# Pacing of the first expert-weight loads during list building, and the time at which the residual rows are loaded in the expert phase

A Trainium2 kernel in raw Bass, reviewed for correctness before it was run.

## The reference

~~~python
import math
import jax, jax.numpy as jnp
from jax import lax
import numpy as np
D_MODEL = 1024
BATCH = 1
SEQ = 1024
DEPTH = 1
DEC_BATCH = 8
DEC_SEQ = 8
PAST_LEN = 8192
PAGE_SIZE = 128
D_MIX = D_MODEL
D_A = D_MIX // 2
D_B = D_MIX - D_A
HEAD_DIM = 128
N_HEADS_A = D_A // HEAD_DIM
CONV_W = 4
CHUNK = 64
POOL_WINDOWS = (2, 4, 8, 16)
N_POOL_GROUPS = len(POOL_WINDOWS)
POOL_GROUP_DIM = D_B // N_POOL_GROUPS
POOL_BUF = max(POOL_WINDOWS) - 1
N_EXPERT_GROUPS = 4
EXPERTS_PER_GROUP = 8
TOP_K_FINE = 2
D_EXPERT = D_MODEL // 4
ALPHA = (2.0 * DEPTH) ** 0.25
BETA_INIT = (8.0 * DEPTH) ** -0.25
LN_EPS = 1e-5
RMS_EPS = 1e-6
L2_EPS = 1e-6
COL_Q = 0
COL_K = D_A
COL_V = 2 * D_A
COL_Z = 3 * D_A
COL_B = 4 * D_A
COL_A = 4 * D_A + N_HEADS_A
COL_P = 4 * D_A + 2 * N_HEADS_A
D_IN_PROJ = COL_P + D_B
kernel_name = "hymba_gdn_pool_hiermoe_deepnorm_step"
def layer_norm(x, g, b):
    xf = x.astype(jnp.float32)
    mu = jnp.mean(xf, -1, keepdims=True)
    var = jnp.mean(jnp.square(xf - mu), -1, keepdims=True)
    y = (xf - mu) * lax.rsqrt(var + LN_EPS) * g.astype(jnp.float32) + b.astype(jnp.float32)
    return y.astype(x.dtype)
def l2norm(x):
    return x * lax.rsqrt(jnp.sum(x * x, -1, keepdims=True) + L2_EPS)
def causal_conv(u, buf, w):
    L = u.shape[1]
    xp = jnp.concatenate([buf.astype(u.dtype), u], axis=1)
    y = sum(xp[:, j:j + L] * w[j] for j in range(CONV_W))
    return jax.nn.silu(y), xp[:, -(CONV_W - 1):]
def gated_delta_rule(q, k, v, g, beta, s0):
    B, L, H, DK = q.shape
    DV = v.shape[-1]
    pad = (-L) % CHUNK
    padt = lambda a: jnp.pad(a, [(0, 0), (0, pad)] + [(0, 0)] * (a.ndim - 2))
    q, k, v, g, beta = (padt(a) for a in (q, k, v, g, beta))
    n = (L + pad) // CHUNK
    def chunks(a):
        a = a.reshape((B, n, CHUNK) + a.shape[2:])
        return jnp.moveaxis(a, (1, 3), (0, 2))
    qc, kc, vc, gc, bc = (chunks(a) for a in (q, k, v, g, beta))
    gc = jnp.cumsum(gc, axis=-1)
    kb = kc * bc[..., None]
    vb = vc * bc[..., None]
    idx = jnp.arange(CHUNK)
    incl = idx[:, None] >= idx[None, :]
    strict = idx[:, None] > idx[None, :]
    diff = gc[..., :, None] - gc[..., None, :]
    decay = jnp.exp(jnp.where(incl, diff, -jnp.inf))
    a_strict = jnp.where(strict, jnp.einsum('nbhid,nbhjd->nbhij', kb, kc) * decay, 0.0)
    m = jnp.eye(CHUNK, dtype=jnp.float32) + a_strict
    rhs = jnp.concatenate([vb, kb * jnp.exp(gc)[..., None]], axis=-1)
    sol = lax.linalg.triangular_solve(m, rhs, left_side=True, lower=True, unit_diagonal=True)
    u_c = sol[..., :DV]
    w_c = sol[..., DV:]
    qk = jnp.einsum('nbhid,nbhjd->nbhij', qc, kc) * decay
    def step(S, xs):
        q_i, k_i, u_i, w_i, qk_i, g_i = xs
        v_new = u_i - jnp.einsum('bhcd,bhde->bhce', w_i, S)
        o = (jnp.einsum('bhcd,bhde->bhce', q_i * jnp.exp(g_i)[..., None], S)
             + jnp.einsum('bhij,bhje->bhie', qk_i, v_new))
        g_last = g_i[..., -1]
        S = (S * jnp.exp(g_last)[..., None, None]
             + jnp.einsum('bhcd,bhce->bhde', k_i * jnp.exp(g_last[..., None] - g_i)[..., None], v_new))
        return S, o
    s_fin, o = lax.scan(step, s0, (qc, kc, u_c, w_c, qk, gc))
    o = jnp.moveaxis(o, (0, 2), (1, 3)).reshape(B, n * CHUNK, H, DV)[:, :L]
    return o, s_fin
def gdn_mixer(proj, conv_buf, s0, conv_w, a_log, dt_bias, norm_w):
    B, L, _ = proj.shape
    qkv, conv_new = causal_conv(proj[..., COL_Q:COL_Q + 3 * D_A], conv_buf, conv_w)
    qkv = qkv.astype(jnp.float32).reshape(B, L, 3, N_HEADS_A, HEAD_DIM)
    q = l2norm(qkv[:, :, 0]) * (HEAD_DIM ** -0.5)
    k = l2norm(qkv[:, :, 1])
    v = qkv[:, :, 2]
    z = proj[..., COL_Z:COL_Z + D_A].astype(jnp.float32).reshape(B, L, N_HEADS_A, HEAD_DIM)
    beta = jax.nn.sigmoid(proj[..., COL_B:COL_B + N_HEADS_A].astype(jnp.float32))
    a = proj[..., COL_A:COL_A + N_HEADS_A].astype(jnp.float32)
    g = -jnp.exp(a_log.astype(jnp.float32)) * jax.nn.softplus(a + dt_bias.astype(jnp.float32))
    o, s_new = gated_delta_rule(q, k, v, g, beta, s0.astype(jnp.float32))
    o = o * lax.rsqrt(jnp.mean(o * o, -1, keepdims=True) + RMS_EPS) * norm_w.astype(jnp.float32)
    o = o * jax.nn.silu(z)
    return o.reshape(B, L, D_A).astype(proj.dtype), conv_new, s_new
def pool_mixer(u, buf, start, pool_w, pool_scale):
    B, L, _ = u.shape
    xp = jnp.concatenate([buf.astype(u.dtype), u], axis=1)
    c = jnp.cumsum(xp.astype(jnp.float32), axis=1)
    c = jnp.concatenate([jnp.zeros((B, 1, D_B), jnp.float32), c], axis=1)
    pos = start + jnp.arange(L)
    means = []
    for gi, w in enumerate(POOL_WINDOWS):
        sl = slice(gi * POOL_GROUP_DIM, (gi + 1) * POOL_GROUP_DIM)
        s = c[:, POOL_BUF + 1:POOL_BUF + 1 + L, sl] - c[:, POOL_BUF + 1 - w:POOL_BUF + 1 - w + L, sl]
        cnt = jnp.minimum(pos + 1, w).astype(jnp.float32)
        means.append(s / cnt[None, :, None])
    d = (jnp.concatenate(means, -1) - u.astype(jnp.float32)).astype(u.dtype)
    d = d.reshape(B, L, N_POOL_GROUPS, POOL_GROUP_DIM)
    y = jnp.einsum('blgc,gcd->blgd', d, pool_w).reshape(B, L, D_B) * pool_scale
    return y, xp[:, -POOL_BUF:]
def hier_moe(h, w_rg, b_rg, w_re, b_re, w_gate, w_up, w_down):
    B, L, _ = h.shape
    lg = (h @ w_rg).astype(jnp.float32) + b_rg.astype(jnp.float32)
    pg = jax.nn.softmax(lg, axis=-1)
    onehot_g = jax.nn.one_hot(jnp.argmax(lg, axis=-1), N_EXPERT_GROUPS, dtype=jnp.float32)
    pg_sel = jnp.sum(pg * onehot_g, -1)
    le = ((h @ w_re).astype(jnp.float32) + b_re.astype(jnp.float32)).reshape(
        B, L, N_EXPERT_GROUPS, EXPERTS_PER_GROUP)
    le_sel = jnp.einsum('blge,blg->ble', le, onehot_g)
    top_v, top_i = lax.top_k(le_sel, TOP_K_FINE)
    wk = jax.nn.softmax(top_v, axis=-1) * pg_sel[..., None]
    w_fine = jnp.einsum('blk,blke->ble', wk, jax.nn.one_hot(top_i, EXPERTS_PER_GROUP, dtype=jnp.float32))
    gate = (onehot_g[..., :, None] * w_fine[..., None, :]).astype(h.dtype)
    y = jnp.zeros_like(h)
    for gi in range(N_EXPERT_GROUPS):
        a = jnp.einsum('bld,edf->blef', h, w_gate[gi])
        b = jnp.einsum('bld,edf->blef', h, w_up[gi])
        act = jax.nn.silu(a) * b * gate[:, :, gi, :, None]
        y = y + jnp.einsum('blef,efd->bld', act, w_down[gi])
    return y
def decoder_layer(x, delta0, conv0, pool0, start, w_in, conv_w, a_log, dt_bias, gdn_norm_w,
                  pool_w, pool_scale, w_out, ln1_g, ln1_b, w_rg, b_rg, w_re, b_re,
                  w_gate, w_up, w_down, ln2_g, ln2_b):
    proj = x @ w_in
    ya, conv_new, delta_new = gdn_mixer(proj, conv0, delta0, conv_w, a_log, dt_bias, gdn_norm_w)
    yb, pool_new = pool_mixer(proj[..., COL_P:COL_P + D_B], pool0, start, pool_w, pool_scale)
    mix = jnp.concatenate([ya, yb], axis=-1) @ w_out
    h = layer_norm(ALPHA * x + mix, ln1_g, ln1_b)
    y = layer_norm(ALPHA * h + hier_moe(h, w_rg, b_rg, w_re, b_re, w_gate, w_up, w_down), ln2_g, ln2_b)
    return y, delta_new, conv_new, pool_new
def setup_inputs(seed: int = 0) -> dict:
    key = jax.random.key(seed)
    ks = jax.random.split(key, 24)
    nrm = lambda k, s, sc: jax.random.normal(k, s, jnp.float32) * sc
    G, E = N_EXPERT_GROUPS, EXPERTS_PER_GROUP
    dt = jnp.exp(jax.random.uniform(ks[6], (DEPTH, N_HEADS_A), minval=math.log(1e-3), maxval=math.log(1e-1)))
    return {
        "x_prompt": nrm(ks[0], (BATCH, SEQ, D_MODEL), 1.0),
        "x_sample": nrm(ks[1], (DEC_BATCH, DEC_SEQ, D_MODEL), 1.0),
        "state_delta": nrm(ks[2], (DEPTH, DEC_BATCH, N_HEADS_A, HEAD_DIM, HEAD_DIM), 0.5),
        "state_conv": nrm(ks[3], (DEPTH, DEC_BATCH, CONV_W - 1, 3 * D_A), 1.0),
        "state_pool": nrm(ks[4], (DEPTH, DEC_BATCH, POOL_BUF, D_B), 1.0),
        "w_in": nrm(ks[5], (DEPTH, D_MODEL, D_IN_PROJ), D_MODEL ** -0.5),
        "conv_w": nrm(ks[7], (DEPTH, CONV_W, 3 * D_A), CONV_W ** -0.5),
        "a_log": jnp.log(jax.random.uniform(ks[8], (DEPTH, N_HEADS_A), minval=1.0, maxval=16.0)),
        "dt_bias": dt + jnp.log(-jnp.expm1(-dt)),
        "gdn_norm_w": 1.0 + nrm(ks[9], (DEPTH, HEAD_DIM), 0.02),
        "pool_w": nrm(ks[10], (DEPTH, N_POOL_GROUPS, POOL_GROUP_DIM, POOL_GROUP_DIM), POOL_GROUP_DIM ** -0.5),
        "pool_scale": 1.0 + nrm(ks[11], (DEPTH, D_B), 0.02),
        "w_out": nrm(ks[12], (DEPTH, D_MIX, D_MODEL), BETA_INIT * D_MIX ** -0.5),
        "ln1_g": 1.0 + nrm(ks[13], (DEPTH, D_MODEL), 0.02),
        "ln1_b": nrm(ks[14], (DEPTH, D_MODEL), 0.02),
        "w_rg": nrm(ks[15], (DEPTH, D_MODEL, G), D_MODEL ** -0.5),
        "b_rg": nrm(ks[16], (DEPTH, G), 0.01),
        "w_re": nrm(ks[17], (DEPTH, D_MODEL, G * E), D_MODEL ** -0.5),
        "b_re": nrm(ks[18], (DEPTH, G * E), 0.01),
        "w_gate": nrm(ks[19], (DEPTH, G, E, D_MODEL, D_EXPERT), D_MODEL ** -0.5),
        "w_up": nrm(ks[20], (DEPTH, G, E, D_MODEL, D_EXPERT), D_MODEL ** -0.5),
        "w_down": nrm(ks[21], (DEPTH, G, E, D_EXPERT, D_MODEL), BETA_INIT * D_EXPERT ** -0.5),
        "ln2_g": 1.0 + nrm(ks[22], (DEPTH, D_MODEL), 0.02),
        "ln2_b": nrm(ks[23], (DEPTH, D_MODEL), 0.02),
    }
def reference(x_prompt, x_sample, state_delta, state_conv, state_pool, w_in, conv_w, a_log, dt_bias,
              gdn_norm_w, pool_w, pool_scale, w_out, ln1_g, ln1_b, w_rg, b_rg, w_re, b_re,
              w_gate, w_up, w_down, ln2_g, ln2_b):
    yp, ys = x_prompt, x_sample
    dp_l, cp_l, pp_l, ds_l, cs_l, ps_l = [], [], [], [], [], []
    for l in range(DEPTH):
        wts = (w_in[l], conv_w[l], a_log[l], dt_bias[l], gdn_norm_w[l], pool_w[l], pool_scale[l],
               w_out[l], ln1_g[l], ln1_b[l], w_rg[l], b_rg[l], w_re[l], b_re[l],
               w_gate[l], w_up[l], w_down[l], ln2_g[l], ln2_b[l])
        d0 = jnp.zeros((BATCH, N_HEADS_A, HEAD_DIM, HEAD_DIM), jnp.float32)
        c0 = jnp.zeros((BATCH, CONV_W - 1, 3 * D_A), x_prompt.dtype)
        p0 = jnp.zeros((BATCH, POOL_BUF, D_B), x_prompt.dtype)
        yp, dp, cp, pp = decoder_layer(yp, d0, c0, p0, 0, *wts)
        ys, ds, cs, ps = decoder_layer(ys, state_delta[l], state_conv[l], state_pool[l], PAST_LEN, *wts)
        dp_l.append(dp.astype(state_delta.dtype)); cp_l.append(cp.astype(state_conv.dtype))
        pp_l.append(pp.astype(state_pool.dtype)); ds_l.append(ds.astype(state_delta.dtype))
        cs_l.append(cs.astype(state_conv.dtype)); ps_l.append(ps.astype(state_pool.dtype))
    delta_prompt = jnp.stack(dp_l)
    conv_prompt = jnp.stack(cp_l)
    pool_prompt = jnp.stack(pp_l)
    delta_sample = jnp.stack(ds_l)
    conv_sample = jnp.stack(cs_l)
    pool_sample = jnp.stack(ps_l)
    return (yp, ys, delta_prompt, conv_prompt, pool_prompt, delta_sample, conv_sample, pool_sample)
_drawn_inputs = setup_inputs
def setup_inputs(seed=0):
    import zlib
    import numpy as np
    out = dict(_drawn_inputs(seed))
    spreads = {}
    factors = {'gdn_norm_w': 19.269,
     'pool_scale': 22.415,
     'b_rg': 20.809,
     'b_re': 15.648,
     'ln2_g': 22.529,
     'ln2_b': 23.184}
    for name, (base, spread) in spreads.items():
        noise = np.random.default_rng([zlib.crc32(name.encode()), seed]).standard_normal(out[name].shape)
        drawn = base * np.exp(spread * noise) if base else spread * noise
        out[name] = __import__('jax').numpy.asarray(drawn.astype(out[name].dtype))
    for name, factor in factors.items():
        out[name] = (out[name] * factor).astype(out[name].dtype)
    return out
~~~

## The kernel before

This version passed the check below.

Parts that the change does not touch are left out, as marked.

~~~python
from contextlib import ExitStack
import numpy as np
import concourse.bass as bass
from concourse import mybir
from concourse.bass import ds
F32 = mybir.dt.float32
I32 = mybir.dt.int32
ALU = mybir.AluOpType
ACT = mybir.ActivationFunctionType
AX = mybir.AxisListType
P = 128
D = 1024
KT = D // P
SEQ = 1024
NSEQ, DSEQ = 8, 8
NS = NSEQ * DSEQ
T = SEQ + NS
PT = SEQ // P
NT = PT + 1
TP = NT * P
H = 4
HD = 128
DA = H * HD
CW = 4
CH = CW - 1
NCONV = 3 * DA // P
G = 4
PH = 15
NCH = NCONV + H + G
COL_BA = 4 * DA
COL_POOL = COL_BA + 2 * H
EPG = 8
NE = G * EPG
FE = 256
ALPHA = 2.0 ** 0.25
LN_EPS, RMS_EPS, L2_EPS = 1e-5, 1e-6, 1e-6
TAIL = 16
NTAIL = TAIL + NS
SLOTS = TP
NLIST = NE + 1
MAXOV = 20
NTILES = NE + MAXOV
SKIP = 1 << 20
CSEG = CH + DSEQ
CRAW = CH + SEQ + NSEQ * CSEG
CFLAT = CRAW - CH
PSEG = PH + DSEQ
PRAW = PH + SEQ + NSEQ * PSEG
NEG = -1e30
CONST = {}
# ... lines 51 to 89 left out
def build(nc, cst_d, x_d, xs_d, sdelta_d, sconv_d, spool_d, w_in_d, conv_w_d, a_log_d, dt_d, gnw_d, pool_w_d,
          pscale_d, w_out_d, ln1g_d, ln1b_d, wrg_d, brg_d, wre_d, bre_d, wg_d, wu_d, wd_d, ln2g_d, ln2b_d,
          yp_o, ys_o, dp_o, cp_o, pp_o, dsm_o, cs_o, ps_o, yb_d, h_d, y2_d, tab_d):
    pe, dve, act, pool, sp = nc.tensor, nc.vector, nc.scalar, nc.gpsimd, nc.sync
    whole = ExitStack()
    def sb(name, shape, dt=F32, ctx=whole):
        return ctx.enter_context(nc.sbuf_tensor(name, shape, dt))
    def pb(name, shape, ctx):
        return ctx.enter_context(nc.psum_tensor(name, shape, F32))
    def phase(stack):
        mine = []
        def sem(name):
            mine.append(nc.alloc_semaphore(name))
# ... lines 103 to 119 left out
    with whole:
# ... lines 121 to 137 left out
        with ExitStack() as c1:
# ... lines 139 to 154 left out
            NX = 4
# ... lines 156 to 169 left out
            S = phase(c1)
# ... lines 171 to 193 left out
            with nc.Block() as block:
                @block.sync
                def _(e):
                    sp.dma_start(cst[:, :], cst_d).then_inc(cst_in, 16)
                    x_v = x_d[0].rearrange("(t p) d -> t p d", p=P)
                    def load_x(i):
                        for q in range(NX):
                            wait(e, x_turned[q % 2], 2 * i + q // 2 - 1)
                            sp.dma_start(xin[q], x_v[ds(NX * i + q, 1)].rearrange("a p d -> (a p) d")
                                         ).then_inc(x_in[q], 16)
                    turns(e, PT // NX, load_x)
# ... lines 205 to 210 left out
                    def load_columns(i):
                        for par in range(2):
                            block_of_columns(i, par, ds((2 * i + par) * P, P))
                    turns(e, NCONV // 2, load_columns)
                    for g in range(G):
# ... lines 216 to 232 left out
                def _(e):
# ... lines 234 to 262 left out
                    def conv_pair(i):
                        wait(e, conv_done, 2 * i)
                        for par in range(2):
                            conv_segments(par, ds(2 * i + par, 1))
                            conv_tail(i + 1, par, ds(2 * i + par, 1))
                    turns(e, NCONV // 2, conv_pair)
                    for g in range(G):
# ... lines 270 to 376 left out
                def _(e):
                    with e.Fori(0, PT // 2) as i:
                        e.wait_ge(x_turned[0], i + 1)
                        act.activation(xT[:, :, ds(2 * i * P, P)],
                                       pj[0][:, 0:D].rearrange("p (k t) -> p k t", t=P), ACT.Copy
                                       ).then_inc(xT_ready[0], 1)
# ... lines 383 to 394 left out
                    def conv_io(i):
                        for par in range(2):
# ... lines 397 to 403 left out
                            e.wait_ge(conv_done, 2 * i + par + 1)
                            c = ds(2 * i + par, 1)
                            act.activation(qkvT[:, c, 0:SEQ].rearrange("p a t -> p (a t)"), cv[:, 0:SEQ], ACT.Silu)
                            act.activation(qkvT[:, c, SEQ:T].rearrange("p a (s t) -> p (a s) t", t=DSEQ),
# ... lines 408 to 449 left out
                def _(e):
                    with e.Fori(0, PT // 2) as i:
                        e.wait_ge(x_turned[1], i + 1)
                        dve.tensor_copy(xT[:, :, ds((2 * i + 1) * P, P)],
                                        pj[1][:, 0:D].rearrange("p (k t) -> p k t", t=P)).then_inc(xT_ready[1], 1)
                    e.wait_ge(hist_turned, 2)
# ... lines 456 to 480 left out
                    def convolve(i):
                        for par in range(2):
# ... lines 483 to 486 left out
                            for j in range(CW):
                                w = ccol[:, ds(c, 1), NSEQ * CH + j:NSEQ * CH + j + 1].rearrange("p a b -> p (a b)")
                                out = cv[:, 0:CFLAT]
                                if j == 0:
# ... lines 491 to 529 left out
        with ExitStack() as c2:
# ... lines 531 to 553 left out
            DIAG = NSEQ * (NS + DSEQ)
# ... lines 555 to 560 left out
            S = phase(c2)
            LV = (2, 4, 8, 16, 32, 64)
            LV_S = (2, 4)
# ... lines 564 to 600 left out
            with nc.Block() as block:
                @block.sync
                def _(e):
                    def load_qk(t):
                        sp.dma_start(stage[:, 0:2 * H, :], qkvT[:, 0:2 * H, ds(t * P, P)]).then_inc(stage_in, 16)
                    def load_v(t):
                        sp.dma_start(stage[:, 2 * H:, :], qkvT[:, 2 * H:, ds(t * P, P)]).then_inc(stage_v_in, 16)
                    def load_yb(t):
                        sp.dma_start(ybt[:, :, :], yb_d[:, :, ds(t * P, P)].rearrange("g p t -> p g t")
                                     ).then_inc(yb_in, 16)
                    load_qk(0)
# ... lines 612 to 615 left out
                    def step(t, prepare, invert, apply, route):
# ... lines 617 to 628 left out
                        if invert and apply:
# ... lines 630 to 632 left out
                            if invert == "prompt":
                                sp.dma_start(xt[:, :], x_d[0, ds(t * P, P), :]).then_inc(xt_in, 16)
                            else:
                                sp.dma_start(xt[0:NS, :], xs_d.rearrange("s t d -> (s t) d")).then_inc(xt_in, 16)
# ... lines 637 to 639 left out
                        if apply:
                            e.wait_ge(h_ready, t)
                            sp.dma_start(h_d[ds(t * P - P, P), :], h[:, :]).then_inc(h_out, 16)
                    tiles(e, step)
                    for hh in range(H):
# ... lines 645 to 650 left out
                def _(e):
                    pool.memset(st[:, :, :], 0.0).then_inc(st_ready, 1)
                    def per_head(a, t):
                        return bc(a[:, ds(t, 1), :].rearrange("p a h -> p (a h)"), P)
                    def step(t, prepare, invert, apply, route):
                        n = t + 1
# ... lines 657 to 868 left out
                def _(e):
                    def flat(a):
                        return a[:, :, :].rearrange("p h d -> p (h d)")
                    def step(t, prepare, invert, apply, route):
# ... lines 873 to 914 left out
                        if prepare:
# ... lines 916 to 918 left out
                            for hh in range(H):
                                bias = ngc[:, ds(n, 1), hh:hh + 1].rearrange("p a h -> p (a h)")
                                last = act.activation(dT[:, hh, :], b[4][:, hh * P:(hh + 1) * P], ACT.Exp, bias=bias)
                            last.then_inc(decay_ready, 1)
# ... lines 923 to 929 left out
                def _(e):
                    def col(a, t):
                        return a[:, ds(t, 1), :].rearrange("p a h -> p (a h)")
                    def step(t, prepare, invert, apply, route):
                        n = t + 1
# ... lines 935 to 952 left out
                        def beside_level(l):
# ... lines 954 to 960 left out
                            if l == 1 and apply == "prompt":
                                e.wait_ge(sd_done, t)
                                for hh in range(H):
                                    last = dve.scalar_tensor_tensor(
                                        out=st[:, hh, :], in0=st[:, hh, :],
                                        scalar=eglast[:, ds(u, 1), hh:hh + 1].rearrange("p a h -> p (a h)"),
                                        in1=b[3][:, hh * P:(hh + 1) * P], op0=ALU.mult, op1=ALU.add)
                                last.then_inc(st_ready, 1)
# ... lines 969 to 972 left out
                            if l == 3 and apply:
                                e.wait_ge(on_turned, t)
                                dve.scalar_tensor_tensor(out=yaT[:, :, :], in0=heads(b[3]), scalar=gnw[:, :],
                                                         in1=szT[:, :, ds(u * P, P)], op0=ALU.mult, op1=ALU.mult
                                                         ).then_inc(ya_ready, 1)
                            if apply == "sample" and l in (1, 2):
# ... lines 979 to 1054 left out
                            e.wait_ge(mv_ready, t)
                            dve.tensor_scalar(mv[:, 1:2], mv[:, 1:2], LN_EPS, None, ALU.add).then_inc(mv2, 1)
                            e.wait_ge(rstd_ready, t)
                            if route:
                                e.wait_ge(h_turned, t - 1)
                                e.wait_ge(h_out, 16 * (t - 1))
                            dve.tensor_scalar(h[:, :], xt[:, :], mv[:, 0:1], rstd[:, :], ALU.subtract, ALU.mult
                                              ).then_inc(hn, 1)
                            e.wait_ge(ln_in, 32)
                            e.wait_ge(hn, t)
                            dve.tensor_tensor(h[:, :], h[:, :], lng[:, :], ALU.mult).then_inc(norm_ready, 1)
                        if apply == "sample":
                            add_states(H - 2)
                            add_states(H - 1)
                    tiles(e, step)
        order = sb("order", [1, NTILES, 2], I32)
        pairs = sb("pairs", [1, 1], I32)
        wgu = [[sb(f"wgu{s}{i}", [P, KT, 2 * FE]) for i in range(2)] for s in range(2)]
        spare_sz = szT[:, :, :].rearrange("p h t -> p (h t)")
        wdn = [[sb(f"wdn{i}", [P, FE // P, D])[:, :, :] for i in range(2)],
               [spare_sz[:, i * 2 * D:(i + 1) * 2 * D].rearrange("p (c d) -> p c d", d=D) for i in range(2)]]
        hres = qkvT[:, :, :].rearrange("p c t -> p (c t)")[:, 0:NT * D].rearrange("p (t d) -> p t d", d=D)
        kept = phase(whole)
        gu_in, dn_in = ([[kept(f"{n}{s}{i}") for i in range(2)] for s in range(2)] for n in ("gu_in", "dn_in"))
        wgu_v = [w[0].rearrange("g n (k p) f -> (g n) p k f", p=P) for w in (wg_d, wu_d)]
        wdn_v = wd_d[0].rearrange("g n (k p) f -> (g n) p k f", p=P)
        def load_gu(s, k, expert):
            for j in range(2):
                sp.dma_start(wgu[s][k][:, :, j * FE:(j + 1) * FE],
                             wgu_v[j][ds(expert, 1)].rearrange("a p k f -> (a p) k f")).then_inc(gu_in[s][k], 16)
        def load_dn(s, k, expert):
            sp.dma_start(wdn[s][k], wdn_v[ds(expert, 1)].rearrange("a p k f -> (a p) k f")
                         ).then_inc(dn_in[s][k], 16)
        with ExitStack() as c3:
            def tmp(name, shape, dt=F32):
                return sb(name, shape, dt, ctx=c3)
            NG = [P, NT, G]
            mx, sm, pg, dl, ex = (tmp(n, [P, NT]) for n in ("mx", "sm", "pg", "dl", "ex"))
            ga, gb, ohg = tmp("ga", NG), tmp("gb", NG), tmp("ohg", NG)
            lem = tmp("lem", [P, NT, G, EPG])
            les, ea, oh1, oh2 = (tmp(n, [P, NT, EPG]) for n in ("les", "ea", "oh1", "oh2"))
            pick = [tmp(f"pick{k}", [P, NT, NE]) for k in range(2)]
            both, pos, work = (tmp(n, [P, NT, NE]) for n in ("both", "pos", "work"))
            base = tmp("base", [P, NT + 1, NE])
            slotf = tmp("slotf", [P, 2, NT])
            sloti = tmp("sloti", [P, 2, NT], I32)
            entry = tmp("entry", [P, 2, NT, 4], I32)
            nov, cuma, cumb = (tmp(n, [P, NE]) for n in ("nov", "cuma", "cumb"))
            cmpm = tmp("cmpm", [P, MAXOV, NE])
            ove, ovs = tmp("ove", [P, MAXOV]), tmp("ovs", [P, MAXOV])
            par1 = tmp("par1", [P, MAXOV // 2])
            par2 = tmp("par2", [P, 1])
            empty = tmp("empty", [P, NLIST * SLOTS // P, 4], I32)
            pp = pb("pp", [P, NT * NE], c3)
            pt = pb("pt", [P, NT * NE], c3)
            S = phase(c3)
            chn, filled, emptied = S("chn"), S("filled"), S("emptied")
            ga_ready, ex_ready, dl_ready, eex_ready = S("ga_ready"), S("ex_ready"), S("dl_ready"), S("eex_ready")
            both_ready, counted, entries_ready, listed = S("both_ready"), S("counted"), S("entries_ready"), S("listed")
            with nc.Block() as block:
                @block.sync
                def _(e):
                    e.wait_ge(filled, 2)
                    sp.dma_start(tab_d.rearrange("(p n) c -> p (n c)", p=P),
                                 empty[:, :, :].rearrange("p n c -> p (n c)")).then_inc(emptied, 16)
                    for n in range(4):
                        load_gu(1 - n // 2, n % 2, n)
                        load_dn(1 - n // 2, n % 2, n)
                    e.wait_ge(emptied, 16)
                @block.gpsimd
                def _(e):
                    pool.memset(empty[:, :, 0:2], SKIP).then_inc(filled, 1)
                    pool.memset(empty[:, :, 2:4], 0).then_inc(filled, 1)
                    e.wait_ge(emptied, 16)
                    for k in range(2):
                        e.wait_ge(entries_ready, 3 + k)
                        for t in range(NT):
                            pool.indirect_dma_start(tab_d, bass.IndirectOffsetOnAxis(ap=sloti[:, k, t:t + 1], axis=0),
                                                    entry[:, k, t, :], None, bounds_check=NLIST * SLOTS - 1,
                                                    oob_is_err=False).then_inc(listed, 16)
                    e.wait_ge(listed, 16 * 2 * NT)
                @block.tensor
                def _(e):
                    e.wait_ge(both_ready, 1)
                    flat = both[:, :, :].rearrange("p t n -> p (t n)")
                    pe.matmul(pp[:, :], C("strict"), flat, start=True, stop=True)
                    pe.matmul(pt[:, :], C("ones"), flat, start=True, stop=True).then_inc(counted, 1)
                @block.scalar
                def _(e):
                    e.wait_ge(ga_ready, 1)
                    act.activation(gb[:, :, :], ga[:, :, :], ACT.Exp).then_inc(ex_ready, 1)
                    e.wait_ge(dl_ready, 1)
                    act.activation(ex[:, :], dl[:, :], ACT.Exp).then_inc(eex_ready, 1)
                @block.vector
                def _(e):
                    chain = [0]
                    def link(ins):
                        chain[0] += 1
                        ins.then_inc(chn, 1)
                        e.wait_ge(chn, chain[0])
                    def wide(a, m):
                        return mid(a, NT)
                    def first_max(values, n, top, scratch, onehot):
                        link(dve.tensor_reduce(top, values, AX.X, ALU.max))
                        link(dve.tensor_tensor(scratch, values, bc(top, n), ALU.is_equal))
                        link(dve.tensor_tensor(scratch, scratch, mid(C(f"w{n}"), NT), ALU.mult))
                        link(dve.tensor_reduce(sm[:, :], scratch, AX.X, ALU.max))
                        link(dve.tensor_tensor(onehot, scratch, bc(sm[:, :], n), ALU.is_equal))
                    lg = logits[:, :, 0:G]
                    first_max(lg, G, mx[:, :], ga[:, :, :], ohg[:, :, :])
                    dve.tensor_tensor(ga[:, :, :], lg, bc(mx[:, :], G), ALU.subtract).then_inc(ga_ready, 1)
                    e.wait_ge(ex_ready, 1)
                    link(dve.tensor_reduce(pg[:, :], gb[:, :, :], AX.X, ALU.add))
                    link(dve.reciprocal(pg[:, :], pg[:, :]))
                    le = logits[:, :, G:].rearrange("p t (g n) -> p t g n", n=EPG)
                    link(dve.tensor_tensor(lem[:, :, :, :], le, bc(ohg[:, :, :], EPG), ALU.mult))
                    link(dve.tensor_tensor(les[:, :, :], lem[:, :, 0, :], lem[:, :, 1, :], ALU.add))
                    link(dve.tensor_tensor(les[:, :, :], les[:, :, :], lem[:, :, 2, :], ALU.add))
                    link(dve.tensor_tensor(les[:, :, :], les[:, :, :], lem[:, :, 3, :], ALU.add))
                    first_max(les[:, :, :], EPG, mx[:, :], ea[:, :, :], oh1[:, :, :])
                    link(dve.tensor_copy(dl[:, :], mx[:, :]))
                    link(dve.scalar_tensor_tensor(out=les[:, :, :], in0=oh1[:, :, :], scalar=NEG, in1=les[:, :, :],
                                                  op0=ALU.mult, op1=ALU.add))
                    first_max(les[:, :, :], EPG, mx[:, :], ea[:, :, :], oh2[:, :, :])
                    dve.tensor_tensor(dl[:, :], mx[:, :], dl[:, :], ALU.subtract).then_inc(dl_ready, 1)
                    for k, oh in enumerate((oh1, oh2)):
                        p4 = pick[k][:, :, :].rearrange("p t (g n) -> p t g n", n=EPG)
                        last = dve.tensor_tensor(p4, bc(ohg[:, :, :], EPG),
                                                 oh[:, :, :].unsqueeze(2).broadcast_to((P, NT, G, EPG)), ALU.mult)
                    link(last)
                    for k in range(2):
                        last = dve.tensor_scalar(pick[k][:, PT, :], pick[k][:, PT, :], C("valid")[:, PT:PT + 1], None,
                                                 ALU.mult)
# ... lines 1188 to 1220 left out
                    src, dst = cuma, cumb
                    link(dve.tensor_copy(src[:, :], nov[:, :]))
                    for sh in (1, 2, 4, 8, 16):
                        dve.tensor_copy(dst[:, 0:sh], src[:, 0:sh])
                        link(dve.tensor_tensor(dst[:, sh:], src[:, sh:], src[:, 0:NE - sh], ALU.add))
                        src, dst = dst, src
                    link(dve.tensor_tensor(cmpm[:, :, :], mid(src[:, :], MAXOV), bc(C("rank"), NE), ALU.is_le))
                    link(dve.tensor_reduce(ove[:, :], cmpm[:, :, :], AX.X, ALU.add))
                    link(dve.tensor_tensor(cmpm[:, :, :], cmpm[:, :, :], mid(nov[:, :], MAXOV), ALU.mult))
                    link(dve.tensor_reduce(ovs[:, :], cmpm[:, :, :], AX.X, ALU.add))
                    link(dve.tensor_tensor(ovs[:, :], C("rank"), ovs[:, :], ALU.subtract))
                    link(dve.tensor_scalar(ovs[:, :], ovs[:, :], float(P), float(P), ALU.mult, ALU.add))
                    link(dve.scalar_tensor_tensor(out=ovs[:, :], in0=ove[:, :], scalar=float(SLOTS), in1=ovs[:, :],
                                                  op0=ALU.mult, op1=ALU.add))
                    link(dve.tensor_scalar(ovs[:, :], ovs[:, :], float(NE * SLOTS), None, ALU.min))
                    link(dve.tensor_scalar(ove[:, :], ove[:, :], float(NE - 1), None, ALU.min))
                    dve.tensor_copy(order[0:1, NE:, 0], ove[0:1, :])
                    dve.tensor_copy(order[0:1, NE:, 1], ovs[0:1, :])
                    dve.tensor_copy(order[0:1, 0:NE, 1], C("slot0")[0:1, :])
                    link(dve.tensor_scalar(order[0:1, 0:NE, 0], C("slot0")[0:1, :], 1.0 / SLOTS, 0.25, ALU.mult,
                                           ALU.add))
                    link(dve.tensor_tensor(par1[:, :], src[:, NE - 1:NE].broadcast_to((P, MAXOV // 2)), C("even"),
                                           ALU.is_gt))
                    link(dve.tensor_reduce(par2[:, :], par1[:, :], AX.X, ALU.add))
                    link(dve.tensor_scalar(pairs[0:1, :], par2[0:1, :], 1.0, None, ALU.max))
        with ExitStack() as c4:
            pr = range(2)
            def two(name, shape, dt=F32):
                return [sb(f"{name}{k}", shape, dt, ctx=c4) for k in pr]
            idg = two("idg", [P, 4], I32)
            ids = [two(f"ids{s}", [P, 4], I32) for s in pr]
            xg, xgT = two("xg", [P, D]), two("xgT", [P, KT, P])
            sg, ac, acT = two("sg", [P, FE]), two("ac", [P, FE]), two("acT", [P, FE // P, P])
            yo = two("yo", [P, D])
            spare = sb("spare4", [P, 4], ctx=c4)
            b = [pb(f"e{i}", [P, 512], c4) for i in range(8)]
            S = phase(c4)
            S2 = lambda n: [S(f"{n}{i}") for i in pr]
            idg_in, gathered, cleared = S2("idg_in"), S2("gathered"), S("cleared")
            ids_in = [S2(f"ids_in{s}") for s in pr]
            xg_turned, xgT_ready, gu_done, silu_ready = S2("xg_turned"), S2("xgT_ready"), S2("gu_done"), S2("silu_ready")
            ac_ready, ac_turned, acT_ready, dn_done = S2("ac_ready"), S2("ac_turned"), S2("acT_ready"), S2("dn_done")
            yo_ready, scattered, carried = S2("yo_ready"), S2("scattered"), S("carried")
            hres_in = S("hres_in")
            def pair_loop(e, head, body, tail=None):
                main = NE // 2
                more = e.value_load(pairs[0:1, 0:1], min_val=1, max_val=MAXOV // 2 - 1)
                head()
                body(1, (0, 0), (1, 0))
                with e.Fori(1, main // 2) as j:
                    body(2 * j, (1, j), (0, j - 1))
                    body(2 * j + 1, (0, j), (1, j))
                with e.Fori(0, more) as q:
                    body(q + main, (0, q + main // 2), (0, q + main // 2 - 1))
                if tail:
                    tail(more + main - 1, (0, more + main // 2 - 1))
            def tile_entry(e, i, k, field, top):
                return e.value_load(order[0:1, ds(2 * i + k, 1), field], min_val=0, max_val=top)
            with nc.Block() as block:
                @block.sync
                def _(e):
                    def load_ids(i, k, s, free):
                        row = tile_entry(e, i, k, 1, NE * SLOTS)
                        wait(e, scattered[k], free)
                        sp.dma_start(ids[s][k][:, :], tab_d[ds(row, P), :]).then_inc(ids_in[s][k], 16)
                    def load_h(t, n):
                        sp.dma_start(hres[:, ds(t, n), :], h_d[ds(t * P, n * P), :].rearrange("(t p) d -> p t d", p=P)
                                     ).then_inc(hres_in, 16)
                    def head():
                        load_ids(0, 0, 1, 0)
                        load_ids(0, 1, 1, 0)
                    def body(i, now, before):
                        s = now[0]
                        if isinstance(i, int) and i == 1:
                            load_ids(1, 0, 0, 0)
                            load_ids(1, 1, 0, 0)
                            return
                        free = i if before[0] == s else i - 1
                        for k in pr:
                            expert = tile_entry(e, i, k, 0, NE - 1)
                            e.wait_ge(gu_done[k], free)
                            load_gu(s, k, expert)
                            e.wait_ge(dn_done[k], free)
                            load_dn(s, k, expert)
                            load_ids(i, k, s, 16 * free)
                        if s == 1:
                            load_h(now[1] - 1, 1)
                    pair_loop(e, head, body)
                    load_h(NE // 4 - 1, NT - NE // 4 + 1)
                    e.wait_ge(hres_in, 16 * (NE // 4))
                @block.gpsimd
                def _(e):
                    for k in pr:
                        pool.memset(xg[k][:, :], 0.0).then_inc(cleared, 1)
                    e.wait_ge(cleared, 2)
                    def carry_wait(c):
                        pool.tensor_tensor(spare[:, c:c + 1], mhalf[:, 0:1], mhalf[:, 0:1], ALU.mult).then_inc(carried, 1)
                    def gather(i, k):
                        e.wait_ge(idg_in[k], 16 * i + 16)
                        wait(e, xg_turned[k], i)
                        carry_wait(k)
                        pool.indirect_dma_start(xg[k][:, :], None, h_d,
                                                bass.IndirectOffsetOnAxis(ap=idg[k][:, 1:2], axis=0),
                                                bounds_check=TP - 1, oob_is_err=False).then_inc(gathered[k], 16)
                    def scatter(i, k, used):
                        e.wait_ge(yo_ready[k], 2 * i + 2)
                        carry_wait(2 + k)
                        pool.indirect_dma_start(y2_d, bass.IndirectOffsetOnAxis(ap=ids[used[0]][k][:, 0:1], axis=0),
                                                yo[k][:, :], None, bounds_check=2 * TP - 1, oob_is_err=False
                                                ).then_inc(scattered[k], 16)
                    def head():
                        gather(0, 0)
                        gather(0, 1)
                        e.wait_ge(carried, 2)
                        gather(1, 0)
                        gather(1, 1)
                    def body(i, now, before):
                        e.wait_ge(carried, 4 * i)
                        gather(i + 1, 0)
                        scatter(i - 1, 0, before)
                        gather(i + 1, 1)
                        scatter(i - 1, 1, before)
                    def tail(m, now):
                        e.wait_ge(carried, 4 * m + 4)
                        scatter(m, 0, now)
                        scatter(m, 1, now)
                        for k in pr:
                            e.wait_ge(scattered[k], 16 * m + 16)
                            e.wait_ge(gathered[k], 16 * m + 32)
                    pair_loop(e, head, body, tail)
                @block.tensor
                def _(e):
                    def turn_x(i, k):
                        e.wait_ge(gathered[k], 16 * i + 16)
                        wait(e, xgT_ready[1 - k], 2 * i if k == 0 else 2 * i + 2)
                        for c in range(KT):
                            bank, at = b[c // H], (c % H) * P
                            last = pe.transpose(bank[:, at:at + P], xg[k][:, c * P:(c + 1) * P], C("ident"))
                        last.then_inc(xg_turned[k], 1)
                    def gate_up(i, k, used):
                        s, uses = used
                        e.wait_ge(xgT_ready[k], 2 * i + 2)
                        e.wait_ge(gu_in[s][k], 32 * uses + 32)
                        for c in range(KT):
                            last = pe.matmul(b[2 + k][:, :], xgT[k][:, c, :], wgu[s][k][:, c, :],
                                             start=(c == 0), stop=(c == KT - 1))
                        last.then_inc(gu_done[k], 1)
                    def turn_ac(i, k):
                        e.wait_ge(ac_ready[k], i + 1)
                        for c in range(FE // P):
                            last = pe.transpose(b[4 + k][:, c * P:(c + 1) * P], ac[k][:, c * P:(c + 1) * P],
                                                C("ident"))
                        last.then_inc(ac_turned[k], 1)
                    def down(i, k, used):
                        s, uses = used
# ... lines 1376 to 1384 left out
                    def head():
# ... lines 1386 to 1388 left out
                        turn_ac(0, 0)
                    def body(i, now, before):
                        turn_x(i, 0)
                        gate_up(i - 1, 1, before)
                        down(i - 1, 0, before)
                        turn_ac(i - 1, 1)
                        turn_x(i, 1)
                        gate_up(i, 0, now)
                        down(i - 1, 1, before)
                        turn_ac(i, 0)
                    def tail(m, now):
                        gate_up(m, 1, now)
                        down(m, 0, now)
                        turn_ac(m, 1)
                        down(m, 1, now)
                    pair_loop(e, head, body, tail)
                def x_turned_s(e, i, k):
                    e.wait_ge(xg_turned[k], i + 1)
                    act.activation(xgT[k][:, 0:H, :].rearrange("p c t -> p (c t)"), b[0][:, :], ACT.Copy
                                   ).then_inc(xgT_ready[k], 1)
                    act.dma_start(idg[k][:, :], tab_d[ds(tile_entry(e, i + 1, k, 1, NE * SLOTS), P), :]
                                  ).then_inc(idg_in[k], 16)
                def silu(e, i, k):
# ... lines 1412 to 1422 left out
                def _(e):
                    def head():
# ... lines 1425 to 1429 left out
                        ac_turned_s(e, 0, 0)
                    def body(i, now, before):
                        x_turned_s(e, i, 0)
                        silu(e, i - 1, 1)
# ... lines 1434 to 1438 left out
                        ac_turned_s(e, i, 0)
                    def tail(m, now):
                        silu(e, m, 1)
                        out_s(e, m, 0)
# ... lines 1443 to 1461 left out
                def _(e):
                    def head():
                        x_turned_v(e, 0, 0)
                        x_turned_v(e, 0, 1)
                        gate(e, 0, 0, (1, 0))
                    def body(i, now, before):
                        x_turned_v(e, i, 0)
                        gate(e, i - 1, 1, before)
                        out_v(e, i - 1, 0)
                        x_turned_v(e, i, 1)
                        gate(e, i, 0, now)
                        out_v(e, i - 1, 1)
                    def tail(m, now):
                        gate(e, m, 1, now)
                        out_v(e, m, 0)
                        out_v(e, m, 1)
                    pair_loop(e, head, body, tail)
        with ExitStack() as c5:
            NB = 3
# ... lines 1481 to 1490 left out
            S = phase(c5)
# ... lines 1492 to 1496 left out
            with nc.Block() as block:
                @block.sync
                def _(e):
                    y2_v = y2_d.rearrange("(t k) d -> t (k d)", k=2)
                    def load(i, k, m=P):
                        wait(e, summed[k], i)
                        sp.dma_start(picked[k][0:m, :], y2_v[ds((NB * i + k) * P, m), :]).then_inc(in_ready[k], 16)
                    def store(i, k):
                        e.wait_ge(out_ready[k], i + 1)
                        sp.dma_start(yp_o[0, ds((NB * i + k) * P, P), :], res[k][:, :]).then_inc(stored[k], 16)
                    load(0, 0)
                    sp.dma_start(lng[:, :], ln2g_d.broadcast_to((P, D))).then_inc(ln_in, 16)
# ... lines 1509 to 1567 left out
                def _(e):
                    def front(i, k):
# ... lines 1570 to 1577 left out
                        r = res[k][:, :]
                        dve.scalar_tensor_tensor(out=r, in0=hres[:, ds(NB * i + k, 1), :].rearrange(
                            "p a d -> p (a d)"), scalar=ALPHA, in1=ysum[k][:, :], op0=ALU.mult, op1=ALU.add
                            ).then_inc(ysum_read[k], 1)
# ... lines 1582 to 1603 left out
INPUTS = ["x_prompt", "x_sample", "state_delta", "state_conv", "state_pool", "w_in", "conv_w", "a_log", "dt_bias",
          "gdn_norm_w", "pool_w", "pool_scale", "w_out", "ln1_g", "ln1_b", "w_rg", "b_rg", "w_re", "b_re",
          "w_gate", "w_up", "w_down", "ln2_g", "ln2_b"]
OUTPUTS = [(1, SEQ, D), (NSEQ, DSEQ, D), (1, 1, H, HD, HD), (1, 1, CH, 3 * DA), (1, 1, PH, G * P),
           (1, NSEQ, H, HD, HD), (1, NSEQ, CH, 3 * DA), (1, NSEQ, PH, G * P)]
def kernel(**inputs):
# ... lines 1610 to 1615 left out
    args = [nc.dram_tensor(name, a.shape, mybir.dt.from_np(a.dtype), kind="ExternalInput").ap()
            for name, a in arrays.items()]
    for i, shape in enumerate(OUTPUTS):
        args.append(nc.dram_tensor(f"out_{i}_dram", shape, F32, kind="ExternalOutput").ap())
    args.append(nc.dram_tensor("pooled_dram", (G, P, TP), F32, kind="Internal").ap())
    args.append(nc.dram_tensor("h_dram", (TP, D), F32, kind="Internal").ap())
    args.append(nc.dram_tensor("picked_dram", (2 * TP, D), F32, kind="Internal").ap())
    args.append(nc.dram_tensor("lists_dram", (NLIST * SLOTS, 4), I32, kind="Internal").ap())
# ... lines 1624 to 1627 left out
~~~

## The change

During routing, the sync queue used to issue the weights of four experts at once, ahead of the small indirect writes that build the token lists. The new version loads only the first pair at once and releases the second pair piece by piece as the list writes complete, so that bulk transfers and list writes share the DMA engines. In the expert phase, all nine tiles of `h` are fetched into `hres` near the start instead of one per loop trip. This takes that load out of the steady loop and leaves one wait at the end.

~~~diff
--- before.py
+++ after.py
@@ -1116,11 +1116,16 @@
                 def _(e):
                     e.wait_ge(filled, 2)
                     sp.dma_start(tab_d.rearrange("(p n) c -> p (n c)", p=P),
                                  empty[:, :, :].rearrange("p n c -> p (n c)")).then_inc(emptied, 16)
-                    for n in range(4):
-                        load_gu(1 - n // 2, n % 2, n)
-                        load_dn(1 - n // 2, n % 2, n)
+                    for k in range(2):
+                        load_gu(1, k, k)
+                        load_dn(1, k, k)
+                    for k in range(2):
+                        e.wait_ge(listed, 16 * (8 * k + 1))
+                        load_gu(0, k, 2 + k)
+                        e.wait_ge(listed, 16 * (8 * k + 6))
+                        load_dn(0, k, 2 + k)
                     e.wait_ge(emptied, 16)
                 @block.gpsimd
                 def _(e):
                     pool.memset(empty[:, :, 0:2], SKIP).then_inc(filled, 1)
@@ -1282,19 +1287,18 @@
                     def load_ids(i, k, s, free):
                         row = tile_entry(e, i, k, 1, NE * SLOTS)
                         wait(e, scattered[k], free)
                         sp.dma_start(ids[s][k][:, :], tab_d[ds(row, P), :]).then_inc(ids_in[s][k], 16)
-                    def load_h(t, n):
-                        sp.dma_start(hres[:, ds(t, n), :], h_d[ds(t * P, n * P), :].rearrange("(t p) d -> p t d", p=P)
-                                     ).then_inc(hres_in, 16)
                     def head():
                         load_ids(0, 0, 1, 0)
                         load_ids(0, 1, 1, 0)
                     def body(i, now, before):
                         s = now[0]
                         if isinstance(i, int) and i == 1:
                             load_ids(1, 0, 0, 0)
                             load_ids(1, 1, 0, 0)
+                            for t in range(NT):
+                                sp.dma_start(hres[:, t, :], h_d[t * P:(t + 1) * P, :]).then_inc(hres_in, 16)
                             return
                         free = i if before[0] == s else i - 1
                         for k in pr:
                             expert = tile_entry(e, i, k, 0, NE - 1)
@@ -1302,13 +1306,10 @@
                             load_gu(s, k, expert)
                             e.wait_ge(dn_done[k], free)
                             load_dn(s, k, expert)
                             load_ids(i, k, s, 16 * free)
-                        if s == 1:
-                            load_h(now[1] - 1, 1)
                     pair_loop(e, head, body)
-                    load_h(NE // 4 - 1, NT - NE // 4 + 1)
-                    e.wait_ge(hres_in, 16 * (NE // 4))
+                    e.wait_ge(hres_in, 16 * NT)
                 @block.gpsimd
                 def _(e):
                     for k in pr:
                         pool.memset(xg[k][:, :], 0.0).then_inc(cleared, 1)
~~~

## The check

The check is the build for the chip, then a run in the instruction-level simulator with its race detector on. The run must end, and the outputs must be finite and agree with the reference within bounds. The ways it can end:

A. it passes
B. a data race: two accesses to the same memory (SBUF, PSUM or DRAM) that nothing orders, a PSUM bank conflict among them
C. a semaphore race: a wait that different increments can meet, or an increment or clear that is not ordered with a wait and can change what the wait sees
D. deadlock or hang: instructions wait on each other for ever, whether the build finds the cycle, the simulator stops, or the run times out
E. NaN or inf turns up in an output or on the way
F. wrong values: finite, but they differ from the reference by more than the check allows
G. a read of memory that was never written or still holds another tile's data, or an access out of bounds
H. the build refuses the kernel: no space, an operand or instruction that the hardware rules do not allow, or a check of the builder such as low-precision accumulation
I. the chip stops the program with an error

## The review, before the run

**Weight slots and experts.** The old loop `load_gu(1 - n // 2, n % 2, n)` gave (s,k,expert) = (1,0,0), (1,1,1), (0,0,2), (0,1,3). The new loops give the same four. `gu_in[s][k]` still gets 32 and `dn_in[s][k]` 16 before the expert phase, so waits such as `e.wait_ge(gu_in[s][k], 32 * uses + 32)` keep their meaning. `wgu` and `wdn` lie outside the routing phase's temporaries. The part of `wdn` that aliases `szT` was already loaded in this block. Safe.

**`hres`.** The old version loaded tiles 0..6 in the loop (`now[1] - 1` for j = 1..7), then tiles 7 and 8 in one DMA, and waited for 16·8. The new one issues nine DMAs on distinct `hres[:, t, :]` and waits for `16 * NT` = 144, the full total. Both sides are [128, 1024]. `h_d` was finished in an earlier block, and the gathers already read it from the start of this phase. `hres` lies over `qkvT`, whose shown uses end with the second phase. The trip with literal i == 1 is traced once, so the nine loads are issued once. Many DMAs share `hres_in`, but its only wait is for the whole sum, so completion order does not matter. Safe.

**Deadlock.** Sync waits for `listed` at 16·1, 16·6, 16·9 and 16·14, all below 16·18 = 288. The writers on gpsimd need `emptied`, issued by sync before any of these waits, and `entries_ready` from vector. Neither depends on the delayed loads. No cycle.

**Clearing `listed`.** Both waiters are inside the block, and the semaphore belongs to the phase of that block. No new hazard shows here.

**The intermediate waits on `listed`.** This is the least trusted place. The producer is
`for t in range(NT): pool.indirect_dma_start(...).then_inc(listed, 16)`.
It issues nine DMAs for k = 0 and nine for k = 1, with no wait on `listed` between them. The only waits in the loop are for `entries_ready`, which says nothing about completion. Up to 18 DMAs can therefore be in flight on one semaphore.

Previously the only shown wait was `e.wait_ge(listed, 16 * 2 * NT)`, the complete sum, which only one set of increments can meet. The new `e.wait_ge(listed, 16 * (8 * k + 1))` waits for 16 while nine or more increments may be outstanding. Any of them can satisfy it. The same holds for 96 and 224. Even 144, which equals the nine writes of k = 0, can be reached by mixing in k = 1 writes, because gpsimd does not wait for the first nine to complete.

The Trainium skill's DMA page states that DMAs through one engine or queue are not ordered in completion. It also says that two in flight on one semaphore make an intermediate count ambiguous, and advises one semaphore per in-flight slot.

The waits only pace the loads. No data read depends on which list write landed, so values and memory ordering are unaffected. A checker of semaphore determinism can still object, since it looks at the wait and its possible increments. The rest of the kernel suggests the rule matters: `x_in[q]`, `stage_in` against `stage_v_in`, `gu_in[s][k]`, `ids_in[s][k]` and `gathered[k]` are split so that partial waits are never shared by concurrent transfers. The remaining doubt is whether the detector treats transfers on the single gpsimd queue as completing in order. In that case each threshold would be determinate and the kernel would pass.

**Numerics, shapes, space.** Arithmetic, allocations and list contents are unchanged.

A 0.30, B 0.03, C 0.62, D 0.02, E 0.005, F 0.01, G 0.005, H 0.005, I 0.005

Forecast: C

## The result

The version failed with a semaphore race.

~~~text
SemaphoreRace: SP (I-3285) waits for semaphore $118 listed >= 16, which can be met by Pool (I-3303) (incremented it to 16) and also by Pool (I-3355) (incremented it to 288): on hardware the wait may pass after either.
~~~

## The repair

A later version passed the same check. Against the failing version:

~~~diff
--- before.py
+++ after.py
@@ -1099,50 +1099,54 @@
             slotf = tmp("slotf", [P, 2, NT])
             sloti = tmp("sloti", [P, 2, NT], I32)
             entry = tmp("entry", [P, 2, NT, 4], I32)
             nov, cuma, cumb = (tmp(n, [P, NE]) for n in ("nov", "cuma", "cumb"))
             cmpm = tmp("cmpm", [P, MAXOV, NE])
             ove, ovs = tmp("ove", [P, MAXOV]), tmp("ovs", [P, MAXOV])
             par1 = tmp("par1", [P, MAXOV // 2])
             par2 = tmp("par2", [P, 1])
             empty = tmp("empty", [P, NLIST * SLOTS // P, 4], I32)
+            pace = tmp("pace", [P, 4])
             pp = pb("pp", [P, NT * NE], c3)
             pt = pb("pt", [P, NT * NE], c3)
             S = phase(c3)
-            chn, filled, emptied = S("chn"), S("filled"), S("emptied")
+            chn, filled, emptied, paced = S("chn"), S("filled"), S("emptied"), S("paced")
             ga_ready, ex_ready, dl_ready, eex_ready = S("ga_ready"), S("ex_ready"), S("dl_ready"), S("eex_ready")
             both_ready, counted, entries_ready, listed = S("both_ready"), S("counted"), S("entries_ready"), S("listed")
             with nc.Block() as block:
                 @block.sync
                 def _(e):
                     e.wait_ge(filled, 2)
                     sp.dma_start(tab_d.rearrange("(p n) c -> p (n c)", p=P),
                                  empty[:, :, :].rearrange("p n c -> p (n c)")).then_inc(emptied, 16)
                     for k in range(2):
                         load_gu(1, k, k)
                         load_dn(1, k, k)
                     for k in range(2):
-                        e.wait_ge(listed, 16 * (8 * k + 1))
+                        e.wait_ge(paced, 2 * k + 1)
                         load_gu(0, k, 2 + k)
-                        e.wait_ge(listed, 16 * (8 * k + 6))
+                        e.wait_ge(paced, 2 * k + 2)
                         load_dn(0, k, 2 + k)
                     e.wait_ge(emptied, 16)
                 @block.gpsimd
                 def _(e):
                     pool.memset(empty[:, :, 0:2], SKIP).then_inc(filled, 1)
                     pool.memset(empty[:, :, 2:4], 0).then_inc(filled, 1)
                     e.wait_ge(emptied, 16)
                     for k in range(2):
                         e.wait_ge(entries_ready, 3 + k)
                         for t in range(NT):
                             pool.indirect_dma_start(tab_d, bass.IndirectOffsetOnAxis(ap=sloti[:, k, t:t + 1], axis=0),
                                                     entry[:, k, t, :], None, bounds_check=NLIST * SLOTS - 1,
                                                     oob_is_err=False).then_inc(listed, 16)
+                            if t in (0, NT // 2):
+                                pool.memset(pace[:, 2 * k + t // (NT // 2):2 * k + t // (NT // 2) + 1], 0.0
+                                            ).then_inc(paced, 1)
                     e.wait_ge(listed, 16 * 2 * NT)
                 @block.tensor
                 def _(e):
                     e.wait_ge(both_ready, 1)
                     flat = both[:, :, :].rearrange("p t n -> p (t n)")
                     pe.matmul(pp[:, :], C("strict"), flat, start=True, stop=True)
                     pe.matmul(pt[:, :], C("ones"), flat, start=True, stop=True).then_inc(counted, 1)
                 @block.scalar
                 def _(e):
~~~

## Which parts matter

Each of these was run through the same check:

- only the part of the repair at lines 1108 to 1108 (from `pp = pb("pp", [P, NT * NE], c3)`) of the failing version: failed with a semaphore race, as before
- only the part of the repair at lines 1111 to 1111 (from `chn, filled, emptied = S("chn"), S("filled"), S("emptied")`) of the failing version: failed with a semaphore race, as before
- the repair without its part at lines 1124 to 1126 (from `e.wait_ge(listed, 16 * (8 * k + 1))`) of the failing version: failed with a semaphore race, as before
- the repair without its part at lines 1140 to 1140 (from `e.wait_ge(listed, 16 * 2 * NT)`) of the failing version: deadlocked ("DeadlockException: Deadlock detected! / simulate(): machine quiescent with 5 timeline(s) still parked — deadlock: /   core 0 I-3285: parked on SemWait { wait: SyncWait { sync_type: semaphore, id: 111, ant_name: Some("paced"), wait_mode: sem_ge_imm, wait_value: Some(1), wait_reg: None }, receive_overhead_ns: 0 }")

## Why

**The fault.** The gpsimd block issues its list writes with `.then_inc(listed, 16)`, nine per k (`NT` is 9), eighteen in all. Inside the loops nothing waits on `listed`. The only waits there are `e.wait_ge(entries_ready, 3 + k)`, which say that entries exist to be written, not that earlier writes have landed. Up to eighteen DMAs can therefore be in flight on one semaphore.

The old code, as far as it is printed, waited on `listed` only once, at `e.wait_ge(listed, 16 * 2 * NT)`, that is 288. That is the whole sum, so the wait can pass only when every write has completed.

The change adds four partial waits on the sync queue. `e.wait_ge(listed, 16 * (8 * k + 1))` gives 16 and 144. `e.wait_ge(listed, 16 * (8 * k + 6))` gives 96 and 224.

**The message.** It concerns the wait for 16. In the simulated order I-3303 brought the count to 16 and I-3355 brought it to 288, which is 18 × 16, the last increment. No wait orders the last write after the completion of the first, so the detector takes either increment as one that could lift the count from 0 to 16. The wait does not identify the event it is meant to stand for. By the same count, 96, 144 and 224 are also ambiguous. The tool printed only the first wait, so this is not run for the others.

**What the repair does.** After the list writes t = 0 and t = 4 of each k, gpsimd runs a small `pool.memset(pace[...], 0.0).then_inc(paced, 1)`. Sync now waits for `paced` at 1, 2, 3 and 4. The four increments come from ordinary instructions of one engine, one step each, and each wait names one of them. The sum wait on `listed` stays.

This cures the fault and does not merely quiet the checker, but it also changes what is waited for. The release now follows gpsimd's progress through issuing the list writes, not their completion. That does no harm to the values, because the loads fetch weights and read nothing from the list; how well it paces was not measured. The kernel already had a similar device: `carry_wait` in the expert phase increments `carried` from a small pool instruction.

**What the partial runs decide.** Adding only the `pace` tensor, or only the `paced` semaphore, left the race. They are just declarations that the other parts need. The repair without the changed waits raced as before, so moving the waits off `listed` is what removes the race.

The repair without the memsets deadlocked. In sync's code, I-3285 is the wait `paced` >= 1, which comes after the first four calls of `load_gu` and `load_dn`. The missing holder is the memset after write t = 0 in the gpsimd loop. Without it nothing increments `paced`. This is a wait with no producer, not a cycle.

**What has nothing to do with it.** The early loading of `hres`, with its wait for `16 * NT`, and the immediate load of slot 1 are the same in the failing and the passing version.

**Not settled.** Pacing on true completion, for instance with a separate semaphore for each awaited write, is not run. The deadlock text prints only one of its five parked timelines, so the other four are not identified.

## On a chip

On a chip the wait could pass on increments from other list writes: the Trainium skill's DMA page says that when DMAs in flight share a semaphore, a later one's early completions can fill the count of an earlier one. By the code shown, this only shifts when the second pair of weight loads starts. No data read depends on these waits, and the full wait for 288 still guards the lists, so the harm would be imprecise pacing, not wrong values.

## The review in hindsight

The forecast was right. The deciding step was to look for what orders the list writes among themselves: "The only waits in the loop are for `entries_ready`, which says nothing about completion." From that came up to eighteen DMAs on one semaphore, and the conclusion that any of them can satisfy the wait for 16. The message says the same of that wait, naming both the first increment and the one that reached 288.

Separating the effect on values from the ambiguity of the wait was also correct. It kept wrong values and data races low although the letter was a failure.

The one doubt left open was whether the detector takes transfers on the single gpsimd queue as completing in order. The message settles it: they are not so taken. The review had already cited the skill's statement that completions are unordered, so the doubt concerned only the checker, and 0.30 for a pass was generous.

Its clearing of the `hres` loads and the four slots holds up, since the repaired version keeps those calls and passes. The waits on `listed` that it cleared of deadlock were replaced in the repair, but the message shows the count reaching 288 in the failing run, so the list writes were not held up.

## What to carry to other kernels

When a change adds a wait for a partial count on a semaphore that several DMAs increment, count how many of them can be in flight at that point. If more than the awaited ones can be, and nothing orders the others after the completion of the awaited ones, the wait is a semaphore race even when it only paces work and no data depends on it. The waits here for the complete sum of all increments, 288 on `listed` and `16 * NT` on `hres_in`, were accepted. Where pacing is all that is wanted, one way is to increment a separate semaphore from ordinary instructions of the issuing engine; this marks issue, not completion, so it must not guard any use of the data that the DMAs move. Add the producer together with the new wait, since the wait alone deadlocks.
